# A change to a kernel

A Trainium2 kernel in raw Bass. Each change is traced through the code before it is run; then its result is given, and at the end why.

## The inputs

From the reference program:

~~~python
D_MODEL = 2048
BATCH = 1
SEQ = 256
DEPTH = 1
CHUNK = 64
Q_BLOCK = 128
MEM_LEN = 256
EPS = 1e-6
CONV_WIDTH = 1024
SHORT_CONV_K = 3
DIFF_HEADS = 8
DIFF_QK_DIM = 64
DIFF_V_DIM = 2 * DIFF_QK_DIM
DIFF_QK_WIDTH = DIFF_HEADS * 2 * DIFF_QK_DIM
DIFF_WIDTH = DIFF_HEADS * DIFF_V_DIM
CROSS_HEADS = 4
CROSS_HEAD_DIM = 256
CROSS_WIDTH = CROSS_HEADS * CROSS_HEAD_DIM
N_BRANCH = 3
D_FF = 5632
FFN_CONV_K = 3
IN_SPLITS = (CONV_WIDTH, CONV_WIDTH, CONV_WIDTH, DIFF_QK_WIDTH, DIFF_QK_WIDTH, DIFF_WIDTH, CROSS_WIDTH)
IN_WIDTH = sum(IN_SPLITS)
IN_OFFSETS = tuple(int(o) for o in np.cumsum(IN_SPLITS)[:-1])
kernel_name = "hybrid_gated_conv_diffattn_memxattn_block"
_drawn_inputs = setup_inputs
def setup_inputs(seed: int = 0) -> dict:
    key = jax.random.key(seed)
    ks = jax.random.split(key, 26)
    def nrm(k, shape, scale):
        return jax.random.normal(k, shape, jnp.float32) * scale
    def gain(k, shape):
        return 1.0 + 0.05 * jax.random.normal(k, shape, jnp.float32)
    L, D = DEPTH, D_MODEL
    return {
        "x": nrm(ks[0], (BATCH, SEQ, D), 1.0),
        "mem": nrm(ks[1], (BATCH, MEM_LEN, D), 1.0),
        "g_mix_pre": gain(ks[2], (L, D)),
        "w_in": nrm(ks[3], (L, D, IN_WIDTH), D ** -0.5),
        "w_gate": nrm(ks[4], (L, D, N_BRANCH * D), D ** -0.5),
        "b_gate": nrm(ks[5], (L, N_BRANCH * D), 0.02),
        "conv_w": nrm(ks[6], (L, SHORT_CONV_K, CONV_WIDTH), SHORT_CONV_K ** -0.5),
        "w_conv_out": nrm(ks[7], (L, CONV_WIDTH, D), CONV_WIDTH ** -0.5),
        "lambda_q1": nrm(ks[8], (L, DIFF_QK_DIM), 0.1),
        "lambda_k1": nrm(ks[9], (L, DIFF_QK_DIM), 0.1),
        "lambda_q2": nrm(ks[10], (L, DIFF_QK_DIM), 0.1),
        "lambda_k2": nrm(ks[11], (L, DIFF_QK_DIM), 0.1),
        "g_diff_sub": gain(ks[12], (L, DIFF_V_DIM)),
        "w_diff_out": nrm(ks[13], (L, DIFF_WIDTH, D), DIFF_WIDTH ** -0.5),
        "g_mem": gain(ks[14], (L, D)),
        "w_mem_kv": nrm(ks[15], (L, D, 2 * CROSS_WIDTH), D ** -0.5),
        "w_cross_out": nrm(ks[16], (L, CROSS_WIDTH, D), CROSS_WIDTH ** -0.5),
        "w_o": nrm(ks[17], (L, D, D), D ** -0.5),
        "g_mix_post": gain(ks[18], (L, D)),
        "g_ffn_pre": gain(ks[19], (L, D)),
        "w_up": nrm(ks[20], (L, D, 2 * D_FF), D ** -0.5),
        "ffn_conv_w": nrm(ks[21], (L, FFN_CONV_K, 2 * D_FF), FFN_CONV_K ** -0.5),
        "w_down": nrm(ks[22], (L, D_FF, D), D_FF ** -0.5),
        "g_ffn_post": gain(ks[23], (L, D)),
    }
def setup_inputs(seed=0):
    import zlib
    import numpy as np
    out = dict(_drawn_inputs(seed))
    spreads = {}
    factors = {'b_gate': 8.0, 'lambda_k1': 8.0, 'lambda_q2': 8.0, 'g_mem': 8.0}
    for name, (base, spread) in spreads.items():
        noise = np.random.default_rng([zlib.crc32(name.encode()), seed]).standard_normal(out[name].shape)
        drawn = base * np.exp(spread * noise) if base else spread * noise
        out[name] = __import__('jax').numpy.asarray(drawn.astype(out[name].dtype))
    for name, factor in factors.items():
        out[name] = (out[name] * factor).astype(out[name].dtype)
    return out
~~~

## The kernel

This version passes the check below. Parts that the changes do not touch are left out, as marked.

~~~python
from contextlib import ExitStack
import concourse.bass as bass
from concourse import mybir
F32 = mybir.dt.float32
F32R = mybir.dt.float32r
ALU = mybir.AluOpType
ACT = mybir.ActivationFunctionType
AX = mybir.AxisListType
P = 128
NT = 2
TOK = NT * P
CW = 512
BPC = CW // P
KB = 2
RING = 4
EPS = 1e-6
LAMBDA_INIT = 0.8 - 0.6 * 1.0
AHEAD = 1
MID = [(0, 0), (0, 1), (0, 2), (0, 3), (1, 0), (1, 1), (1, 2), (1, 3)]
# ... lines 20 to 26 stand in the diff
                       g_ffn_pre, w_up, ffn_conv_w, w_down, g_ffn_post, out):
    D = x.shape[2]
    CONV = conv_w.shape[2]
    FF = w_down.shape[1]
    CROSS = w_cross_out.shape[1]
    DIFF = w_diff_out.shape[1]
    DH, DQK = 8, 64
    CH, CHD = 4, CROSS // 4
    DK = D // P
    HK = CONV // P
    FK = FF // P
    NCH = D // CW
    NUP = FF // CW
    GATE_OF = (0, 2, 1)
    assert x.shape[1] == TOK and mem.shape[1] == TOK and DIFF == DH * P and CONV == DIFF == CROSS
# ... lines 42 to 47 left out
    TI = {p: k for k, p in enumerate(turned)}
# ... lines 49 to 61 left out
    G_UNITS = 11
# ... lines 63 to 66 left out
    N_DN = N_UP + 2 * NUP * CB
# ... lines 68 to 70 left out
    E_DN = E_UP + NUP
    with ExitStack() as ctx:
# ... lines 73 to 77 left out
        RA = CONST + CONST_SIZE
# ... lines 79 to 136 left out
        g_last = at("g_last", RA + 16 * K, [P, D])
# ... lines 138 to 208 left out
        S_hi = [at(f"S_hi{f}", o, [P, 4, KB, P], F32R) for f, (o, _) in enumerate(S_AT)]
        whole = [at(f"whole{f}", o, [P, 2 * KB, TOK]) for f, (o, _) in enumerate(S_AT)]
        S_lo = [at(f"S_lo{f}", o, [P, 4, KB, P], F32R) for f, (_, o) in enumerate(S_AT)]
        S_sum = [at(f"S_sum{f}", o, [P, 4, KB, P]) for f, (_, o) in enumerate(S_AT)]
# ... lines 213 to 219 left out
        PS = ctx.enter_context(nc.psum_tensor("PS", [P, 8, CW], F32))
# ... lines 221 to 229 left out
        bias_in, xres_in, gpost_in, glast_in = (sem(n) for n in ("bias_in", "xres_in", "gpost_in", "glast_in"))
# ... lines 231 to 269 left out
        silu_done, prod_done, act_hi_done, act_lo_done = (sem(n) for n in ("silu_done", "prod_done", "act_hi_done", "act_lo_done"))
        down_first = sem("down_first")
        s_sums, s_hi_done, s_ready = sem("s_sums"), sem("s_hi_done"), sem("s_ready")
        b_sums, q_copied, folds, added = (sem(n) for n in ("b_sums", "q_copied", "folds", "added"))
        down_sq, down_y, down_sum, out_ready, out_stored = (sem(n) for n in ("down_sq", "down_y", "down_sum", "out_ready", "out_stored"))
# ... lines 275 to 278 left out
        def p_table():
            u = 0
            for b in [(c, i) for c in range(3) for i in range(CB)] + [(3, i) for i in range(4)]:
                p_unit[b] = u
                p_loads.append(b)
                u += 1
            for c in PAIRS:
# ... lines 286 to 288 left out
                u += G_UNITS
                for b in [(c, i) for i in range(2, CB)] + [(c + 1, 2), (c + 1, 3)]:
                    p_unit[b] = u
                    p_loads.append(b)
                    u += 1
            for i in range(4, CB):
                p_unit[NP - 1, i] = u
                p_loads.append((NP - 1, i))
# ... lines 297 to 299 left out
        p_at = {b: k for k, b in enumerate(p_loads)}
        def p_passed(c, u):
            if u == G_UNITS - 1:
# ... lines 303 to 315 left out
            return side[c if c == PAIRS[0] else PAIRS[1]]
        def raw_base(k, n):
            return 16 * len(range((RING_LOADS + k) % RING, RING_LOADS, RING)) + 4 * (n - N_BR)
        def cols(w, k0, c0):
            return w[0, k0 * P:(k0 + KB) * P, bass.ds(c0, CW)].rearrange("(c p) n -> p c n", p=P)
        mix_order = ([(0, i) for i in range(CB - KB)] + [(1, i) for i in range(CB - KB)]
                     + [(c, i) for c in range(2) for i in range(CB - KB, CB)])
        def mix_block(c, i):
            return mix_order[CB * c + i] if c < 2 else (c, i)
        def gate_slot(j):
            return gate_conv[:, bass.ds(BPC * j, BPC), :]
        def value_slot(j):
            return value_conv[:, bass.ds(BPC * j, BPC), :]
        def gate_block(j, b):
# ... lines 330 to 342 stand in the diff
        for p in range(2):
            for b in PRE[p]:
                unit[b] = u
                loads.append(b)
                freed[b] = (dve_at, 0, u + 1)
                u, dve_at = u + 1, dve_at + 1
            for f in range(QUADS[p]):
                g = QUADS[0] * p + f
                at_group[p, f] = u
                b11, b12, b21, b22 = (2 * p, 2 * f), (2 * p + 1, 2 * f), (2 * p, 2 * f + 1), (2 * p + 1, 2 * f + 1)
                s1, s4, s7, s9 = INNER[p][f]
                loads += [b11, b12, s1, b22, s4, s7, b21, s9]
                for b, place, du in ((s1, 2, 1), (s4, 7, 4), (b22, 9, 6), (s7, 10, 7), (b21, 12, 8), (s9, 13, 9)):
                    freed[b] = (dve_at + place, 0, u + du + 1)
                freed[b11], freed[b12] = (dve_at + 1, 1, 4 * g + 1), (dve_at + 3, 1, 4 * g + 2)
# ... lines 358 to 368 stand in the diff
                freed[b] = (dve_at, 0, u + 1)
                u, dve_at = u + 1, dve_at + 1
        UNITS = u
        raw_slot, landed_at, before = {}, {}, {}
        held, filled = [None] * RING, [0] * RING
        for k, b in enumerate(loads):
            r = k if k < RING else min(range(RING), key=lambda r: freed[held[r]][0])
            before[b] = (0, k - RING + 1) if k < RING else freed[held[r]][1:]
            held[r] = b
            filled[r] += 1
            raw_slot[b], landed_at[b] = r, raw_base(r, N_DN) + 16 * filled[r]
        assert sorted(loads) == [(c, i) for c in range(NCH) for i in range(DB)]
        def last_group(p):
            return N_DN + at_group[p, QUADS[p] - 1]
        def C_bank(c, t):
            return PS[:, 2 * (c % 2) + t, :]
        Q1, Q5, Q6, Q7 = (PS[:, 4 + k, :] for k in range(4))
        def y_chunk(c, t):
            return y_down[:, t, c * CW:(c + 1) * CW]
        @block.sync
        def _(sp):
# ... lines 390 to 396 left out
            def constants():
# ... lines 398 to 403 left out
                for n, l in enumerate((lambda_q1, lambda_k1, lambda_q2, lambda_k2)):
# ... lines 405 to 423 left out
            def proj_load(c, i):
# ... lines 425 to 427 left out
                elif k >= RING:
# ... lines 429 to 434 left out
            def side_load(c, k):
# ... lines 436 to 438 left out
                elif c == PAIRS[1]:
# ... lines 440 to 443 left out
            for c in range(3):
                for i in range(CB):
# ... lines 446 to 450 left out
                    elif c == 0 and i < NCH:
# ... lines 452 to 545 left out
                        if jp is not None and i < P // SQ:
                            move_squares(jp, half, i)
            up_step(0, None)
            up_step(1, 0)
            with sp.Fori(2, NUP) as j:
                up_step(j, j - 1)
            for k, (c, i) in enumerate(loads):
                by_sum, count = before[c, i]
                if by_sum:
                    sp.wait_ge(b_sums, count)
                else:
                    sp.wait_ge(lo_ready, N_DN + count)
                r = raw_slot[c, i]
                sp.dma_start(raw[r][:], cols(w_down, i * KB, c * CW)).then_inc(raw_in[r], 16)
                if k < P // SQ:
# ... lines 561 to 567 stand in the diff
                for g in range(NCH):
                    sp.wait_ge(out_ready, NCH * t + g + 1)
                    sp.dma_start(out[0, t * P:(t + 1) * P, g * CW:(g + 1) * CW],
                                 y_down[:, t, g * CW:(g + 1) * CW]).then_inc(out_stored, 16)
            sp.wait_ge(out_stored, 16 * NT * NCH)
        @block.gpsimd
        def _(pool):
            nc.gpsimd.memset(ident[:], 0.0).then_inc(zero_ready, 1)
            nc.gpsimd.memset(minus_half[:], -0.5).then_inc(zero_ready, 1)
            pool.wait_ge(zero_ready, 2)
            nc.gpsimd.affine_select(out=ident[:], in_=ident[:], compare_op=ALU.not_equal, fill=1.0, base=0,
                                    pattern=[[-1, P]], channel_multiplier=1).then_inc(ident_ready, 1)
            rms_count = [0]
            def rms(dst, sums, width, n=NT):
                nc.gpsimd.tensor_scalar(mean_sq[:, 0:n], sums, 1.0 / width, EPS, ALU.mult, ALU.add).then_inc(rms_mean, 1)
# ... lines 583 to 632 left out
            def head_norm(h):
                pool.wait_ge(d_sq, h + 1)
                pool.sem_inc(norm_pace, 1)
                nc.gpsimd.tensor_scalar(ms_o[:], sq_o[:], 1.0 / P, EPS, ALU.mult, ALU.add).then_inc(d_ms, 1)
# ... lines 637 to 655 left out
        def _(act):
            act.dma_start(gmem_rows[0:DK, :], g_mem[0].rearrange("(b p) -> b p", p=P)).then_inc(gmem_in, 16)
            act.sem_inc(down_sq, AHEAD)
# ... lines 659 to 678 left out
            def row_squares(n, src, dst, t):
                if n:
                    act.wait_ge(squares, n)
                nc.scalar.activation(junk_wide[:], src[:, t, :], ACT.Square, accum_out=dst[:, t:t + 1]).then_inc(squares, 1)
# ... lines 683 to 687 left out
            def after_projection(c):
# ... lines 689 to 697 left out
                elif name == "dv":
                    evacuate(c, n_end, v_tok[:, :, s], r_x)
                elif name == "cc":
# ... lines 701 to 703 left out
                elif name != "cv":
# ... lines 705 to 853 left out
            def branch_step(r, j, jp):
                q = NCH * r + j
                n = N_BR + SB * q
                for i in range(SB):
# ... lines 858 to 863 left out
                    if i == 0 and not (first and r == 0) and (first or r < 2):
                        act.wait_ge(d_o, q)
                        for t in range(NT):
                            last = nc.scalar.activation(p_diff[:, t, 0:P], PS[:, 5, t * P:(t + 1) * P], ACT.Square,
# ... lines 868 to 886 left out
                    if r < 2:
                        if i == 4:
                            act.wait_ge(d_top, q + 1)
                            for t, (s0, s1) in enumerate(((0, P), (P, 3 * P))):
# ... lines 891 to 905 left out
            def mix_squares(c):
                act.wait_ge(block_done, N_O + CB * (c + 1) + (CB - KB if c == 0 else 0))
                for t in range(NT):
                    if c or t:
                        act.wait_ge(mix_sq, NT * c + t)
                    nc.scalar.activation(junk[:], ACC[c % 2][:, t, :], ACT.Square,
# ... lines 912 to 929 left out
            def last_squares(t):
# ... lines 931 to 935 left out
                nc.scalar.activation(junk[:], ACC[1][:, t, :], ACT.Square, accum_out=sq_part[:, t, NCH - 1:NCH]).then_inc(mix_sq, 1)
            def new_squares(t):
                act.wait_ge(x_new, NCH * (t + 1))
                act.wait_ge(mix_sq, NT * NCH + t)
                nc.scalar.activation(junk_wide[:], x_res[:, t, :], ACT.Square, accum_out=sq_h2[:, t:t + 1]).then_inc(mix_sq, 1)
# ... lines 941 to 994 left out
            def value_done(j, i):
                if i == 3:
                    up_first_tap(j, 1, value_block)
                if i == 7:
                    act.wait_ge(prod_done, AHEAD + j + 1)
                    if not isinstance(j, int):
                        act.sem_inc(act_pace, 1)
                    nc.scalar.activation(act_hi[:, bass.ds(BPC * j, BPC), :], value_slot(j), ACT.Copy).then_inc(act_hi_done, 1)
            def up_step(j, jp):
# ... lines 1004 to 1006 left out
                else:
                    for i in range(CB):
                        split(n, i)
                        gate_done(jp, i)
                for i in range(CB):
                    split(n, CB + i)
                    if jp is not None:
                        value_done(jp, i)
                    if i == 2:
                        up_evacuate(j, 0)
            up_step(0, None)
            with act.Fori(1, NUP) as j:
                up_step(j, j - 1)
            def down_squares(c):
# ... lines 1021 to 1027 stand in the diff
                nc.scalar.activation(w_hi[(n - N_DN) % RING][:], src[:], ACT.Copy).then_inc(hi_ready, 1)
            def down_split(b, n=None):
                r = raw_slot[b]
                act.wait_ge(raw_in[r], landed_at[b])
                down_hi(N_DN + unit[b] if n is None else n, raw[r])
            def left_hi(f):
                act.wait_ge(s_sums, 5 * (f + 1))
                nc.scalar.activation(S_hi[f][:], S_sum[f][:], ACT.Copy).then_inc(s_hi_done, 1)
            def summed_hi(n, k, src):
                act.wait_ge(b_sums, k)
                down_hi(n, src)
            def seven(p, f):
                n, k = N_DN + at_group[p, f], 4 * (QUADS[0] * p + f)
                s1, s4, s7, s9 = INNER[p][f]
                down_split((2 * p, 2 * f), n)
# ... lines 1043 to 1058 stand in the diff
                    act.wait_ge(block_done, n + 1)
                    nc.scalar.activation(y_chunk(2 * p, 0), Q1, ACT.Copy).then_inc(q_copied, 1)
                summed_hi(n + 10, k + 4, B_sum)
# ... lines 1062 to 1082 stand in the diff
                down_split(b)
            down_squares(2)
            for t in range(NT):
                if t == 0:
                    act.wait_ge(down_first, 1)
                else:
                    act.wait_ge(block_done, N_DN + UNITS)
                act.wait_ge(down_sq, AHEAD + NT * (NCH - 1) + t)
                nc.scalar.activation(y_chunk(NCH - 1, t), C_bank(NCH - 1, t), ACT.Square,
                                     accum_out=sq_part2[:, t, NCH - 1:NCH]).then_inc(down_sq, 1)
        @block.vector
        def _(dve):
            def split(n, i, inc=1):
                dve.wait_ge(hi_ready, n + i + 1)
                nc.vector.tensor_tensor(w_lo[i % RING][:], raw[i % RING][:], w_hi[i % RING][:].bitcast(F32),
                                        ALU.subtract).then_inc(lo_ready, inc)
            def prepare(G, g, src, gains, hi, lo, blocks=range(BPC)):
                for b in blocks:
# ... lines 1101 to 1103 left out
                    last = nc.vector.scalar_tensor_tensor(out=lo[:, kb, :], in0=src[:, b, :], scalar=gains[:, kb:kb + 1],
                                                          in1=hi[:, kb, :].bitcast(F32), op0=ALU.mult, op1=ALU.subtract)
                    if b % KB == KB - 1:
                        last.then_inc(prep_lo, 1)
            dve.sem_inc(prod_done, AHEAD)
            dve.sem_inc(act_lo_done, AHEAD)
# ... lines 1110 to 1113 left out
            def constants():
# ... lines 1115 to 1118 left out
                nc.vector.tensor_scalar(g_sub[:], vecs[:, NV - 1:NV], 1.0 - LAMBDA_INIT, None, ALU.mult).then_inc(const_ready, 1)
                dve.wait_ge(lam_in, 64)
                nc.vector.tensor_tensor(lam_prod[:], lam_rows[:, 0:4:2, :], lam_rows[:, 1:4:2, :], ALU.mult).then_inc(lam_mul, 1)
                dve.wait_ge(lam_mul, 1)
                nc.vector.tensor_reduce(lam_dots[:], lam_prod[:], AX.X, ALU.add).then_inc(lam_dot, 1)
            def middle_tap(k, dst, taps):
                dve.wait_ge(tap0, conv_count(k) + 1)
                for b in range(BPC):
                    last = nc.vector.scalar_tensor_tensor(out=dst[:, b, 1:TOK], in0=proj_ch[:, b, 0:TOK - 1], scalar=taps(1, b),
                                                          in1=dst[:, b, 1:TOK], op0=ALU.mult, op1=ALU.add)
                last.then_inc(tap1, 1)
            def last_tap(k, dst, taps):
                dve.wait_ge(tap1, conv_count(k) + 1)
                for b in range(BPC):
                    last = nc.vector.scalar_tensor_tensor(out=dst[:, b, 2:TOK], in0=proj_ch[:, b, 0:TOK - 2], scalar=taps(0, b),
                                                          in1=dst[:, b, 2:TOK], op0=ALU.mult, op1=ALU.add)
# ... lines 1135 to 1137 left out
            def evacuate_conv(c):
# ... lines 1139 to 1141 left out
                for t in range(NT):
                    for b in range(BPC):
                        w = slice(b * P, (b + 1) * P)
                        last = nc.vector.scalar_tensor_tensor(out=proj_stage[:, :, b, t, :], in0=p_bank(c)[:, t, w].rearrange("p (m n) -> p m n", n=SQ),
                                                              scalar=r_x[:, t:t + 1], in1=cc_sb[:, t, w].rearrange("p (m n) -> p m n", n=SQ),
                                                              op0=ALU.mult, op1=ALU.mult)
# ... lines 1148 to 1162 left out
            def after_projection(c, i):
# ... lines 1164 to 1167 left out
                if i == 4 and name == "cb":
                    dve.wait_ge(turned_done, TI[proj[c]] + 1)
                    dve.wait_ge(turned_read, CONVS.index(("cv", 1)) + 1)
                    nc.vector.tensor_tensor(y_tmp[:], proj_ch[:], convT[:, s, :], ALU.mult).then_inc(turned_read, 1)
# ... lines 1172 to 1189 left out
            def token_sums():
# ... lines 1191 to 1194 left out
                nc.vector.tensor_tensor(T_whole[:], hT_hi[:, 0:2 * KB, :].bitcast(F32), hT_lo[:, 0:2 * KB, :].bitcast(F32), ALU.add).then_inc(t_sums, 1)
                dve.wait_ge(t_sums, 1)
                nc.vector.tensor_tensor(T_sum[:, 0, :, :], a21, a22, ALU.add).then_inc(t_sums, 1)
# ... lines 1198 to 1202 left out
            def proj_step(c, i):
# ... lines 1204 to 1242 left out
                if 0 <= h < CH:
                    if i == 3:
# ... lines 1245 to 1250 left out
                        nc.vector.tensor_scalar(neg_top[:, 0, :], top[:, 0, :], -CHD ** -0.5, None, ALU.mult).then_inc(x_top, 1)
                    if i == 5:
# ... lines 1253 to 1255 left out
                        for t in range(NT):
                            for kb in range(NT):
                                last = nc.vector.tensor_scalar(p_stage[:, :, NT * t + kb, :],
                                                               p_cross[:, t, kb * P:(kb + 1) * P].rearrange("p (m n) -> p m n", n=SQ),
                                                               inv_e[:, 0, t:t + 1], None, ALU.mult)
# ... lines 1261 to 1277 left out
            def proj_group(c):
# ... lines 1279 to 1291 left out
                elif g == 1:
                    dve.wait_ge(block_done, p_end(3))
                else:
                    dve.wait_ge(lo_ready, p_group[c - 2] + G_UNITS)
# ... lines 1296 to 1319 left out
                nc.vector.tensor_tensor(p_bank(c + 1)[:, 0, :], p_bank(c)[:, 1, :], q5[:], ALU.add).then_inc(p_folds, 1)
# ... lines 1321 to 1326 left out
                nc.vector.tensor_tensor(p_bank(c + 1)[:, 1, :], p_bank(c)[:, 1, :], q5[:], ALU.add).then_inc(p_folds, 1)
# ... lines 1328 to 1353 left out
            def gate_product(r, jp, q_prev):
# ... lines 1355 to 1357 left out
                for t in range(NT):
                    dst = merged[:, t, bass.ds(jp * CW, CW)] if first else gated[:, t, :]
                    last = nc.vector.scalar_tensor_tensor(out=dst, in0=gate_tanh[:, t, :], scalar=1.0, in1=ACC[1][:, t, :],
                                                          op0=ALU.add, op1=ALU.mult)
                last.then_inc(evacuated[1], 1)
                if not first:
# ... lines 1364 to 1367 left out
                    if r == 2:
                        for t in range(NT):
                            for b in range(BPC):
                                last = nc.vector.tensor_tensor(merge_stage[:, :, b, t, :],
                                                               merged[:, t, bass.ds(jp * CW + b * P, P)].rearrange("p (m n) -> p m n", n=SQ),
                                                               gated[:, t, b * P:(b + 1) * P].rearrange("p (m n) -> p m n", n=SQ), ALU.add)
                        last.then_inc(gated_sum, 1)
                    else:
                        nc.vector.tensor_tensor(m, m, gated[:], ALU.add).then_inc(gated_sum, 1)
# ... lines 1377 to 1382 left out
            def merge_lo(j, src):
                dve.wait_ge(mix_hi, j + 1)
                nc.vector.scalar_tensor_tensor(out=mixT_lo[:, bass.ds(BPC * j, BPC), :].rearrange("p a t -> p (a t)"),
                                               in0=src.rearrange("p a t -> p (a t)"), scalar=0.5,
                                               in1=mixT_hi[:, bass.ds(BPC * j, BPC), :].bitcast(F32).rearrange("p a t -> p (a t)"),
                                               op0=ALU.mult, op1=ALU.subtract).then_inc(turned_read, 1)
            def branch_step(r, j, rp, jp):
                q = NCH * r + j
                n = N_BR + SB * q
                for i in range(SB):
# ... lines 1393 to 1399 left out
                    if i == 2 and rp is not None and rp < 2:
# ... lines 1401 to 1403 left out
                        for t in range(NT):
                            last = nc.vector.tensor_scalar(o_stage[:, :, bass.ds(jp, 1), t, :].rearrange("p m h n -> p m (h n)"),
                                                           PS[:, 5, t * P:(t + 1) * P].rearrange("p (m n) -> p m n", n=SQ),
                                                           r_o[:, t:t + 1], None, ALU.mult)
                        last.then_inc(d_on, 1)
                    if isinstance(j, int):
# ... lines 1410 to 1414 left out
                        if (r, j, i) in ((1, 1, 11), (2, 0, 8)):
                            dve.wait_ge(d_hi, r)
                            s = slice(NCH * (r - 1), NCH * r)
                            nc.vector.scalar_tensor_tensor(out=y_diff_lo[:, s, :].rearrange("p a t -> p (a t)"), in0=o_turned.rearrange("p a t -> p (a t)"),
                                                           scalar=g_sub[:, 0:1], in1=y_diff_hi[:, s, :].bitcast(F32).rearrange("p a t -> p (a t)"),
                                                           op0=ALU.mult, op1=ALU.subtract).then_inc(d_lo, 1)
                    if r < 2:
                        if i == 3:
# ... lines 1423 to 1429 left out
                            nc.vector.tensor_scalar(neg_top[:], top[:], -DQK ** -0.5, None, ALU.mult).then_inc(d_top, 1)
                        if i == 5:
# ... lines 1432 to 1434 left out
                            nc.vector.tensor_scalar(lam_inv[:], inv_e[:, :, 1], minus_lam[:, 0:1], None, ALU.mult).then_inc(d_inv, 1)
                            dve.wait_ge(d_inv, 2 * q + 2)
                            for t, (s0, s1) in enumerate(((0, P), (P, 3 * P))):
                                last = nc.vector.tensor_scalar(p_diff[:, 1, s0:s1], p_diff[:, 1, s0:s1], lam_inv[:, t:t + 1], None, ALU.mult)
                            last.then_inc(d_scaled, 1)
                            dve.wait_ge(d_scaled, q + 1)
                            for b, t in enumerate((0, 1, 1)):
                                p0, p1 = (p_diff[:, m, b * P:(b + 1) * P].rearrange("p (m n) -> p m n", n=SQ) for m in range(2))
                                last = nc.vector.scalar_tensor_tensor(out=a_stage[:, :, b, :], in0=p0, scalar=inv_e[:, t, 0:1], in1=p1,
                                                                      op0=ALU.mult, op1=ALU.add)
# ... lines 1445 to 1452 left out
                    if i == 11:
# ... lines 1454 to 1457 left out
                        for t in range(NT):
                            last = nc.vector.scalar_tensor_tensor(out=gate_pre[:, t, :], in0=ACC[0][:, t, :], scalar=r_x[:, t:t + 1],
                                                                  in1=bias_bc[:], op0=ALU.mult, op1=ALU.add)
# ... lines 1461 to 1472 left out
            def mix_out(c):
# ... lines 1474 to 1476 left out
                for t in range(NT):
                    s = slice(c * CW, (c + 1) * CW)
                    last = nc.vector.tensor_tensor(y_mix[:, t, s], ACC[c % 2][:, t, :], g_post[:, s], ALU.mult)
# ... lines 1480 to 1503 left out
            def up_tap(j, half, dst, m, done):
                for b in range(BPC):
                    d = dst(j, b)
                    last = nc.vector.scalar_tensor_tensor(out=d[:, 2 - m:TOK], in0=turned_ch[:, b, 0:TOK - 2 + m],
                                                          scalar=up_taps[:, m, bass.ds(half * FK + BPC * j + b, 1)],
                                                          in1=d[:, 2 - m:TOK], op0=ALU.mult, op1=ALU.add)
# ... lines 1510 to 1519 left out
            def value_done(j, i):
                if i == 2:
                    up_turn(j, 1)
                if i == 4:
                    dve.wait_ge(tap0, 2 * j + 4)
                    up_tap(j, 1, value_block, 1, tap1)
                if i == 5:
                    dve.wait_ge(tap1, 2 * j + 4)
                    up_tap(j, 1, value_block, 0, up_conv)
                if i == 6:
                    dve.wait_ge(up_conv, 2 * j + 2)
                    dve.wait_ge(silu_done, j + 1)
                    nc.vector.tensor_tensor(value_slot(j), gate_slot(j), value_slot(j), ALU.mult).then_inc(prod_done, 1)
                if i == 7:
                    dve.wait_ge(act_hi_done, j + 1)
                    nc.vector.tensor_tensor(act_lo[:, bass.ds(BPC * j, BPC), :], value_slot(j),
                                            act_hi[:, bass.ds(BPC * j, BPC), :].bitcast(F32), ALU.subtract).then_inc(act_lo_done, 1)
            def last_out(t):
                s = slice((NCH - 1) * CW, NCH * CW)
                dve.wait_ge(mix_sq, NT * (NCH - 1) + 1 + t)
                nc.vector.tensor_reduce(sq_mix[:, t:t + 1], sq_part[:, t, :], AX.X, ALU.add).then_inc(mix_sum, 1)
                nc.vector.tensor_tensor(y_mix[:, t, s], ACC[1][:, t, :], g_post[:, s], ALU.mult).then_inc(mix_last, 1)
            def new_x(t, g):
# ... lines 1543 to 1547 left out
                nc.vector.scalar_tensor_tensor(out=x_res[:, t, s], in0=y_mix[:, t, s], scalar=r_mix[:, t:t + 1],
                                               in1=x_res[:, t, s], op0=ALU.mult, op1=ALU.add).then_inc(x_new, 1)
            def middle_lo(p):
                t, g = MID[p]
                dve.wait_ge(mid_hi, p + 1)
                for b in range(BPC):
                    k, s = BPC * g + b, slice(t * P, (t + 1) * P)
                    last = nc.vector.scalar_tensor_tensor(out=h2_lo[:, k, s], in0=MID_T[p][:, b, :], scalar=g_ffn_v[:, k:k + 1],
                                                          in1=h2_hi[:, k, s].bitcast(F32), op0=ALU.mult, op1=ALU.subtract)
# ... lines 1557 to 1587 left out
                nc.vector.tensor_copy(sq_mix[:], sq_h2[:]).then_inc(h2_sq, 1)
            def up_step(j, jp):
                n = N_UP + 2 * CB * j
                if jp is None:
                    middle()
                else:
                    for i in range(CB):
                        split(n, i)
                        gate_done(jp, i)
                for i in range(CB):
                    split(n, CB + i)
                    if jp is not None:
                        value_done(jp, i)
            up_step(0, None)
# ... lines 1602 to 1608 stand in the diff
            def left_sums(f):
                a11, a12, a21, a22 = (whole[f][:, KB * k:KB * k + KB, t * P:(t + 1) * P] for t in range(NT) for k in range(2))
                k = slice(2 * KB * f, 2 * KB * (f + 1))
                dve.wait_ge(block_done, N_DN)
                nc.vector.tensor_tensor(whole[f][:], act_hi[:, k, :].bitcast(F32), act_lo[:, k, :].bitcast(F32), ALU.add).then_inc(s_sums, 1)
                dve.wait_ge(s_sums, 5 * f + 1)
                nc.vector.tensor_tensor(S_sum[f][:, 0, :, :], a21, a22, ALU.add).then_inc(s_sums, 1)
                nc.vector.tensor_tensor(S_sum[f][:, 2, :, :], a11, a21, ALU.subtract).then_inc(s_sums, 1)
                dve.wait_ge(s_sums, 5 * f + 2)
                nc.vector.tensor_tensor(S_sum[f][:, 1, :, :], S_sum[f][:, 0, :, :], a11, ALU.subtract).then_inc(s_sums, 1)
                dve.wait_ge(s_sums, 5 * f + 4)
                nc.vector.tensor_tensor(S_sum[f][:, 3, :, :], a12, S_sum[f][:, 1, :, :], ALU.subtract).then_inc(s_sums, 1)
            def left_lo(f):
                dve.wait_ge(s_hi_done, f + 1)
                nc.vector.tensor_tensor(S_lo[f][:], S_sum[f][:], S_hi[f][:].bitcast(F32), ALU.subtract).then_inc(s_ready, 1)
            def down_lo(n, src):
                dve.wait_ge(hi_ready, n + 1)
                nc.vector.tensor_tensor(w_lo[(n - N_DN) % RING][:], src[:], w_hi[(n - N_DN) % RING][:].bitcast(F32), ALU.subtract).then_inc(lo_ready, 1)
            def down_split(b):
                down_lo(N_DN + unit[b], raw[raw_slot[b]])
# ... lines 1629 to 1631 left out
                dve.wait_ge(raw_in[raw_slot[b]], landed_at[b])
            def fold(p):
                q1, w, v, x = y_chunk(2 * p, 0), y_chunk(2 * p, 1), y_chunk(2 * p + 1, 0), y_chunk(2 * p + 1, 1)
                dve.wait_ge(q_copied, p + 1)
                dve.wait_ge(block_done, last_group(p) + 6)
                if p:
                    dve.wait_ge(block_done, last_group(p) + G_UNITS)
                nc.vector.tensor_tensor(v, Q6, q1, ALU.add).then_inc(folds, 1)
                dve.wait_ge(folds, 4 * p + 1)
                nc.vector.tensor_tensor(w, Q7, v, ALU.add).then_inc(folds, 1)
                nc.vector.tensor_tensor(v, Q5, v, ALU.add).then_inc(folds, 1)
                dve.wait_ge(folds, 4 * p + 2)
                nc.vector.tensor_tensor(x, Q5, w, ALU.add).then_inc(folds, 1)
            def add(c, done):
                dve.wait_ge(folds, 4 * (c // 2) + 4)
                dve.wait_ge(block_done, done)
                for t in range(NT):
                    last = nc.vector.tensor_tensor(C_bank(c, t), C_bank(c, t), y_chunk(c, t), ALU.add)
                last.then_inc(added, 1)
            def seven(p, f):
                n = N_DN + at_group[p, f]
                s1, s4, s7, s9 = INNER[p][f]
                b11, b12, b21, b22 = (raw[raw_slot[b]] for b in ((2 * p, 2 * f), (2 * p + 1, 2 * f), (2 * p, 2 * f + 1), (2 * p + 1, 2 * f + 1)))
                T3 = w_sum[(n + 3 - N_DN) % RING]
                down_lo(n, b11)
                landed((2 * p + 1, 2 * f))
                if p == 0 and f == 0:
                    dve.wait_ge(up_conv, 2 * NUP)
                else:
                    q, e = (p, f - 1) if f else (p - 1, QUADS[0] - 1)
                    dve.wait_ge(lo_ready, N_DN + at_group[q, e] + G_UNITS)
                difference(B_sum, b12, b11)
# ... lines 1664 to 1671 stand in the diff
                down_lo(n + 2, B_sum)
                dve.wait_ge(lo_ready, n + 3)
                difference(B_sum, b22, B_sum)
                down_lo(n + 3, T3)
# ... lines 1676 to 1682 stand in the diff
                dve.wait_ge(lo_ready, n + 6)
# ... lines 1684 to 1717 stand in the diff
                seven(1, f)
            for i, b in enumerate(POST[1]):
                down_split(b)
                if i == 3:
                    fold(1)
                    add(3, last_group(1) + G_UNITS)
            add(2, N_DN + unit[2, DB - 1] + 1)
            down_out(2)
            dve.wait_ge(down_y, NCH - 1)
            for t in range(NT):
                c = slice((NCH - 1) * CW, NCH * CW)
                dve.wait_ge(down_sq, AHEAD + NT * (NCH - 1) + t + 1)
                nc.vector.tensor_reduce(sq_down[:, t:t + 1], sq_part2[:, t, :], AX.X, ALU.add).then_inc(down_sum, 1)
                nc.vector.tensor_tensor(y_down[:, t, c], C_bank(NCH - 1, t), g_last[:, c], ALU.mult).then_inc(down_y, 1)
                dve.wait_ge(rms_ready, 6 + t)
                for g in range(NCH):
                    if g == NCH - 1:
                        dve.wait_ge(down_y, NCH + t)
                    s = slice(g * CW, (g + 1) * CW)
                    nc.vector.scalar_tensor_tensor(out=y_down[:, t, s], in0=y_down[:, t, s], scalar=r_out[:, t:t + 1],
                                                   in1=x_res[:, t, s], op0=ALU.mult, op1=ALU.add).then_inc(out_ready, 1)
        @block.tensor
        def _(pe):
# ... lines 1741 to 1965 left out
            def by_tile(n, a_hi, a_lo, acc, ready, after):
                for t in range(NT):
                    s = slice(t * P, (t + 1) * P)
                    for i in range(CB):
# ... lines 1970 to 1980 left out
                        elif i == CB - 1:
# ... lines 1982 to 2021 left out
            with pe.Fori(1, NUP) as j:
# ... lines 2023 to 2031 left out
            def down_multiply(b, tiles=range(NT), wait=True, count=True):
                (cc, i), n = b, N_DN + unit[b]
                if wait:
                    pe.wait_ge(lo_ready, n + 1)
                for c in range(KB):
                    k, first = KB * i + c, b in FIRST
                    b_hi, b_lo = w_hi[(n - N_DN) % RING][:, c, :], w_lo[(n - N_DN) % RING][:, c, :]
                    for t in tiles:
                        s = slice(t * P, (t + 1) * P)
                        nc.tensor.matmul(C_bank(cc, t), act_hi[:, k, s], b_hi, start=first and c == 0, stop=False, skip_group_check=not first)
                        nc.tensor.matmul(C_bank(cc, t), act_hi[:, k, s], b_lo, start=False, stop=False, skip_group_check=not first)
                        last = nc.tensor.matmul(C_bank(cc, t), act_lo[:, k, s], b_hi, start=False, stop=c == KB - 1, skip_group_check=not first)
                if count:
                    last.then_inc(block_done, 1)
                return last
            def seven(p, f):
                n = N_DN + at_group[p, f]
                s1, s4, s7, s9 = INNER[p][f]
# ... lines 2050 to 2052 left out
                if f == 0:
                    if p == 0:
                        pe.wait_ge(up_out, 2 * NUP)
                    else:
                        pe.wait_ge(down_y, 2)
                if p == 0:
                    pe.wait_ge(act_lo_done, AHEAD + s1[1] // 2 + 1)
                down_multiply(s1)
                if p == 0:
                    pe.wait_ge(s_ready, f + 1)
                product(n + 2, Q5, S_hi[f][:, 0, :, :], S_lo[f][:, 0, :, :], f == 0)
                product(n + 3, Q7, S_hi[f][:, 2, :, :], S_lo[f][:, 2, :, :], f == 0)
                down_multiply(s4)
                product(n + 5, Q6, S_hi[f][:, 1, :, :], S_lo[f][:, 1, :, :], f == 0)
                product(n + 6, C_bank(1, 0), S_hi[f][:, 3, :, :], S_lo[f][:, 3, :, :])
                down_multiply(s7)
                product(n + 8, C_bank(0, 0), block(act_hi, 1, 0), block(act_lo, 1, 0))
                down_multiply(s9)
                product(n + 10, C_bank(0, 1), block(act_hi, 1, 1), block(act_lo, 1, 1))
            pe.wait_ge(up_out, 2 * NUP - 1)
            for b in PRE[0]:
                pe.wait_ge(act_lo_done, AHEAD + b[1] // 2 + 1)
# ... lines 2075 to 2089 stand in the diff
                down_multiply(b)
            pe.wait_ge(added, 3)
            for t in range(NT):
                for b in POST[1][RING:]:
                    last = down_multiply(b, (t,), t == 0, t == 1)
                if t == 0:
                    last.then_inc(down_first, 1)
_INS = ['x', 'mem', 'g_mix_pre', 'w_in', 'w_gate', 'b_gate', 'conv_w', 'w_conv_out', 'lambda_q1', 'lambda_k1',
        'lambda_q2', 'lambda_k2', 'g_diff_sub', 'w_diff_out', 'g_mem', 'w_mem_kv', 'w_cross_out', 'w_o',
        'g_mix_post', 'g_ffn_pre', 'w_up', 'ffn_conv_w', 'w_down', 'g_ffn_post']
def kernel(**inputs):
    import numpy as _np
    import concourse.bacc as _bacc
    from concourse import mybir as _mybir
# ... lines 2104 to 2106 left out
    for name in _INS:
        a = _np.ascontiguousarray(inputs[name])
        arrays[f"in_{name}_dram"] = a
        args.append(nc.dram_tensor(f"in_{name}_dram", a.shape, _mybir.dt.from_np(a.dtype), kind="ExternalInput").ap())
# ... lines 2111 to 2114 left out
~~~

## The check

Each version is built for the chip and then run in the instruction-level simulator with its race detector on. The run must end, and the outputs must be finite and agree with the reference within bounds. A version can fail by a data race, a semaphore race, a deadlock, NaN or inf, wrong values, a read of memory that it has not written, or a refusal by the build. The simulator fills memory that was never written with NaN and refuses most reads of bytes that still belong to an earlier tile.

## Change 1, to the kernel above

~~~diff
--- before.py
+++ after.py
@@ -20,7 +20,7 @@
 SQ = 32
 WARM = 6
 PLAIN = 1
-QUADS = (3, 4)
+QUADS = (4, 4)
 def build_block_kernel(nc, x, mem, g_mix_pre, w_in, w_gate, b_gate, conv_w, w_conv_out,
                        lambda_q1, lambda_k1, lambda_q2, lambda_k2, g_diff_sub, w_diff_out,
                        g_mem, w_mem_kv, w_cross_out, w_o, g_mix_post,
@@ -330,13 +330,13 @@
             return gate_conv[:, bass.ds(BPC * j + b, 1), :].rearrange("p a t -> p (a t)")
         def value_block(j, b):
             return value_conv[:, bass.ds(BPC * j + b, 1), :].rearrange("p a t -> p (a t)")
-        PRE = ([(0, i) for i in range(6, 18)], [(2, i) for i in range(8, 12)])
-        INNER = (([(1, i) for i in range(6, 10)], [(0, 20), (0, 21), (1, 10), (1, 11)], [(1, i) for i in range(14, 18)]),
+        PRE = ([(0, i) for i in range(8, 18)], [(2, i) for i in range(8, 12)])
+        INNER = (([(1, i) for i in range(8, 12)], [(0, 18), (0, 19), (1, 12), (1, 13)], [(0, 20), (0, 21), (1, 14), (1, 15)],
+                  [(1, i) for i in range(16, 20)]),
                  ([(3, i) for i in range(8, 12)], [(2, i) for i in range(12, 16)], [(3, i) for i in range(12, 16)],
                   [(2, 16), (2, 17), (3, 16), (3, 17)]))
-        BETWEEN = (([(0, 18), (0, 19)], [(1, 12), (1, 13)], []), ([], [], [], []))
-        POST = ([(1, i) for i in range(18, 22)], [(2, i) for i in range(18, 22)] + [(3, i) for i in range(18, 22)])
-        FIRST = {(0, 6), (1, 6), (2, 8), (3, 8)}
+        POST = ([(1, 20), (1, 21)], [(2, i) for i in range(18, 22)] + [(3, i) for i in range(18, 22)])
+        FIRST = {(0, 8), (1, 8), (2, 8), (3, 8)}
         unit, at_group = {}, {}
         loads, freed = [], {}
         u = dve_at = 0
@@ -358,11 +358,6 @@
                 for b, du in ((s1, 1), (s4, 4), (s7, 7), (s9, 9)):
                     unit[b] = u + du
                 u, dve_at = u + G_UNITS, dve_at + 15
-                for b in BETWEEN[p][f]:
-                    unit[b] = u
-                    loads.append(b)
-                    freed[b] = (dve_at, 0, u + 1)
-                    u, dve_at = u + 1, dve_at + 1
             for b in POST[p]:
                 unit[b] = u
                 loads.append(b)
@@ -561,7 +556,7 @@
                     move_squares(NUP - 1, 0, k)
                 elif 5 <= k < 5 + P // SQ:
                     move_squares(NUP - 1, 1, k - 5)
-                if k == 34:
+                if k == 30:
                     sp.wait_ge(block_done, N_DN)
                     sp.dma_start(g_last[:], g_ffn_post[0, :].partition_broadcast(P)).then_inc(glast_in, 16)
             for t in range(NT):
@@ -1021,7 +1016,7 @@
                 act.wait_ge(added, (1, 2, 4)[c])
                 for t in range(NT):
                     act.wait_ge(down_sq, AHEAD + NT * c + t)
-                    nc.scalar.activation(y_chunk(c, t), C_bank(c, t), ACT.Square,
+                    nc.scalar.activation((Q5, Q7)[t] if c == 0 else y_chunk(c, t), C_bank(c, t), ACT.Square,
                                          accum_out=sq_part2[:, t, c:c + 1]).then_inc(down_sq, 1)
             def down_hi(n, src):
                 act.wait_ge(block_done, n - RING + 1)
@@ -1043,16 +1038,16 @@
                 if p == 1 and f == 0:
                     down_squares(1)
                 down_split(s1)
-                if p == 0 and f == 0:
-                    value_done(NUP - 1, 7)
-                elif p == 0:
-                    left_hi(f)
                 summed_hi(n + 2, k + 1, B_sum)
                 summed_hi(n + 3, k + 2, w_sum[(n + 3 - N_DN) % RING])
                 down_split(s4)
                 summed_hi(n + 5, k + 3, B_sum)
                 down_split((2 * p + 1, 2 * f + 1), n + 6)
                 down_split(s7)
+                if p == 0 and f == 0:
+                    value_done(NUP - 1, 7)
+                elif p == 0 and f < 3:
+                    left_hi(f + 1)
                 down_split((2 * p, 2 * f + 1), n + 8)
                 down_split(s9)
                 if f == QUADS[p] - 1:
@@ -1062,21 +1057,19 @@
             for i, b in enumerate(PRE[0]):
                 down_split(b)
                 gate_done(NUP - 1, i)
-                value_done(NUP - 1, i - 5 if i - 5 < 7 else -1)
+                value_done(NUP - 1, i - 4)
                 if i == 4:
                     left_hi(0)
+                if i == 8:
+                    left_hi(1)
             for f in range(QUADS[0]):
                 seven(0, f)
-                for b in BETWEEN[0][f]:
-                    down_split(b)
             for b in POST[0]:
                 down_split(b)
             for i, b in enumerate(PRE[1]):
                 down_split(b)
                 if i == 0:
                     down_squares(0)
-                if i == 1:
-                    left_hi(3)
             for f in range(QUADS[1]):
                 seven(1, f)
             for b in POST[1]:
@@ -1602,7 +1595,8 @@
             with dve.Fori(1, NUP) as j:
                 up_step(j, j - 1)
             def down_out(c):
-                dve.wait_ge(down_sq, AHEAD + NT * (c + 1))
+                if c:
+                    dve.wait_ge(down_sq, AHEAD + NT * (c + 1))
                 for t in range(NT):
                     last = nc.vector.tensor_tensor(y_chunk(c, t), C_bank(c, t), g_last[:, c * CW:(c + 1) * CW], ALU.mult)
                 last.then_inc(down_y, 1)
@@ -1664,8 +1658,8 @@
                 if p == 1 and f == 0:
                     down_out(1)
                 down_split(s1)
-                if p == 0 and f:
-                    left_lo(f)
+                if p == 0 and f == 0:
+                    left_lo(1)
                 landed((2 * p + 1, 2 * f + 1))
                 dve.wait_ge(block_done, n + 3 - RING + 1)
                 difference(T3, b22, b12)
@@ -1676,7 +1670,9 @@
                 down_split(s4)
                 down_lo(n + 5, B_sum)
                 if p == 0 and f == 0:
-                    value_done(NUP - 1, 7)
+                    value_done(NUP - 1, 6)
+                elif p == 0 and f < 3:
+                    left_sums(f + 1)
                 down_lo(n + 6, b22)
                 down_split(s7)
                 landed((2 * p, 2 * f + 1))
@@ -1684,34 +1680,33 @@
                 difference(B_sum, b21, B_sum)
                 down_lo(n + 8, b21)
                 down_split(s9)
+                if p == 0 and f == 0:
+                    value_done(NUP - 1, 7)
+                elif p == 0 and f < 3:
+                    left_lo(f + 1)
                 down_lo(n + 10, B_sum)
             for i, b in enumerate(PRE[0]):
                 down_split(b)
                 gate_done(NUP - 1, i)
-                value_done(NUP - 1, i - 5 if i - 5 < 7 else -1)
+                value_done(NUP - 1, i - 4)
                 if i == 3:
                     left_sums(0)
-                if i == 6:
+                if i == 5:
                     left_lo(0)
+                if i == 7:
+                    left_sums(1)
             for f in range(QUADS[0]):
                 seven(0, f)
-                for i, b in enumerate(BETWEEN[0][f]):
-                    down_split(b)
-                    if i == 0:
-                        left_sums(f + 1)
             fold(0)
             for b in POST[0]:
                 down_split(b)
-            add(0, last_group(0) + G_UNITS)
             dve.wait_ge(glast_in, 16)
             for i, b in enumerate(PRE[1]):
                 down_split(b)
                 if i == 0:
-                    left_sums(3)
-                if i == 1:
+                    add(0, last_group(0) + G_UNITS)
+                    dve.wait_ge(added, 1)
                     down_out(0)
-                if i == 2:
-                    left_lo(3)
                 if i == 3:
                     add(1, N_DN + unit[POST[0][-1]] + 1)
             for f in range(QUADS[1]):
@@ -2075,15 +2070,12 @@
                 down_multiply(b)
             for f in range(QUADS[0]):
                 seven(0, f)
-                for b in BETWEEN[0][f]:
-                    pe.wait_ge(act_lo_done, AHEAD + b[1] // 2 + 1)
-                    down_multiply(b)
             for b in POST[0]:
                 down_multiply(b)
             pe.wait_ge(down_y, 1)
+            pe.wait_ge(down_sq, AHEAD + NT)
             for b in PRE[1]:
                 down_multiply(b)
-            pe.wait_ge(s_ready, 4)
             for f in range(QUADS[1]):
                 seven(1, f)
             for b in POST[1][:RING]:
~~~

### Trace

1. The hunks, in order.
- `QUADS` (3,4) becomes (4,4); touches `at_group`, `k`, `S_AT` index f=3 in pair 0.
- `PRE[0]` has 10 blocks, `INNER[0]` 4 groups, `BETWEEN` goes, `POST[0]` has 2 blocks, `FIRST` moves to i=8.
- The `BETWEEN` unit loop goes.
- `g_last` load moves from k=34 to k=30 (`glast_in`).
- `down_squares(0)` writes Q5, Q7 (banks 5, 7: `Q1, Q5, Q6, Q7 = PS[:, 4+k]` gives Q1=4, Q5=5, Q6=6, Q7=7).
- ACT `seven`: `value_done(…,7)` and `left_hi(f+1)` move after `down_split(s7)`.
- ACT main: offset i-4, `left_hi(1)` at i=8, `left_hi(3)` leaves `PRE[1]`.
- `down_out(0)` loses its `down_sq` wait.
- DVE `seven`: `left_lo(1)`, `value_done` 6 and 7, `left_sums(f+1)`, `left_lo(f+1)` move.
- DVE main: offsets; `add(0)` and `down_out(0)` move to `PRE[1]` i=0.
- PE: `down_sq` wait added, `s_ready` 4 and the `BETWEEN` waits removed.

2. Coverage. Chunk 0: quads 0-7, PRE 8-17, inner 18-21. Chunk 1: quads 0-7, inner 8-19, POST 20, 21. All 22 blocks each, so the assert holds. Units relative to N_DN: PRE[0] 0-9, groups at 10, 21, 32, 43, POST[0] 54, 55, PRE[1] 56-59, groups at 60, 71, 82, 93. First writes into the banks are (0,8) and s1=(1,8), both in `FIRST`.

3. Last up chunk, j=10. ACT `value_done(i-4)` with i up to 9 reaches 5: tap at i=7. DVE: turn at i=6, taps at i=8, 9; step 6 after `down_lo(n+5)`, n=10. ACT step 7 follows hi of unit 17 and needs `prod_done`, raised after lo of unit 15, which needs only hi 15. DVE step 7 follows lo of unit 19. `act_lo_done` then reaches AHEAD+11=12. DVE `wait_ge(up_conv, 22)` in seven(0,0) is met by the tap at i=9. No cycle here.

4. Readers of `act` chunk 10 (blocks 20, 21). PE waits `act_lo_done >= 1 + s1[1]//2 + 1`: f=0 gives 6, f=1 s1=(0,18) gives 11, f=2 s1=(0,20) gives 12, f=3 gives 10. f=0 reads blocks 8-11 (chunks 4, 5) under a wait for chunk 4 only, but PRE block 17 already needed 10, chunks through 8. f=1 reads chunks 9 and 6. f=2 reads chunk 10 under 12. POST (1,20) comes after that wait. Covered.

5. `left_*` chain. `left_sums(1)` at DVE i=7, `left_hi(1)` at ACT i=8 needs `s_sums` 10, `left_lo(1)` in seven(0,0). `left_sums(0)` i=3, hi i=4, lo i=5. For f=1, 2: sums after lo n+5, `left_hi` after hi n+7, `left_lo` after lo n+9. `s_ready` 3 and 4 come within groups 1 and 2; PE needs f+1 in group f. The removed `s_ready` 4 is replaced by the f=3 wait. Counts increase in order 0..3. The addresses in `S_AT` are left out, so overlap of S[1..3] with `gate_conv`, `value_conv` or `g_last` at the new times cannot be traced. `left_sums(1)` now runs before the last `value_done` steps; S[3] is now written near unit 37, close to the `g_last` load at k=30.

6. `g_last` load. Loads: 0-9 PRE, 10-17 group 0, 18-25 group 1, 26-33 group 2; k=30 is s4 of group 2. Its `before` wait is on a slot freed inside group 2, so DVE has passed `value_done(7)` in group 0. Before, k=34 fell in group 2 as well (12+8+2+8+2=32). Ordered after the convolution buffers' last read.

7. Fold of pair 0. DVE: `fold(0)` waits `q_copied` 1 and `block_done` 43+6; Q5, Q7, Q6 are products n+2, n+3, n+5, done by count n+6. It writes v, w, x from Q6, Q7, Q5. Meanwhile PE writes banks 0-3 only. Q1 copy writes `y_chunk(0,0)`.

8. `add(0)` waits `folds` 4 and `block_done` 54, then updates banks 0, 1. Then `dve.wait_ge(added, 1)`, then `down_out(0)` reads banks 0, 1 and writes `y_chunk(0,t)`; the own-engine wait orders it after the add. It follows `glast_in` 16.

9. ACT `down_squares(0)` at `PRE[1]` i=0 does `act.wait_ge(added, 1)`, then t=0 waits `down_sq` 1 (preset), and reads `C_bank(0,0)` = bank 0, writing Q5. Q5 and Q7 writes come after `added` 1, which comes after `folds` 4, so the fold's reads are over. PE rewrites Q5 in seven(1,0) after `down_sq` 3. Those accesses are ordered.

10. Does anything order ACT's reads of banks 0, 1 against DVE's reads in `down_out(0)`? Both start on `added >= 1`. ACT beforehand does `down_split((2,8))`, hi of unit 56, which DVE's lo of unit 56 needed before `add(0)`, so ACT sits at the `added` wait when it fires. DVE's wait `down_sq >= AHEAD + 2` is now under `if c:` and skipped for c=0. ACT reads bank 0 then bank 1, all 128 partitions; DVE reads bank 0 then bank 1. No semaphore lies between them. The Trainium skill, page "PSUM — Partial Sum Buffer", states that two engines on one bank and quadrant at once collide, a ScalarE read with a VectorE read included, with wrong data for readers. The change removed the write conflict on `y_chunk` by redirecting the output, but the shared bank read remains, and both are released by the same increment.

11. PE after POST[0]: waits `down_y` 1 and `down_sq` 3, then multiplies unit 56 into banks 0 and 1. DVE lo 56 precedes `add(0)`, which needs `folds` 4 and `block_done` 54; hi 56 needs `block_done` 53. ACT hi 57 follows the squares. `add(1)` at i=3 waits count 56; lo 59 needs hi 59, needing `block_done` 56. No cycle. `down_out(1)` keeps its wait at 5.

12. Operand legality: ACT reading PSUM and writing fp32 PSUM in another bank is allowed; Q5 is [128,512] like `y_chunk`. The `freed` table's `dve_at` offsets within a group are unchanged, and each reload still waits on `lo_ready` or `b_sums`.

13. Weighing. The counts, chains and coverage close without deadlock. The fault the printed lines show is step 10: ACT and DVE read banks 0 and 1 with nothing ordering them, on every schedule, and nearly simultaneous in time. It counts as a PSUM bank conflict. Possible overlaps of the S buffers would also be races, but rest on lines left out. The open doubt is whether a read against a read is flagged by the detector. The forecast is a data race.

Verdict before the run: it fails with a data race (chance of passing: 36 in 100).

### Result

The version failed with a data race.

~~~text
PsumBankConflict: PSUM bank conflict (core 0): Activation READ(PS) and the earlier DVE READ(PS) both use PSUM bank 0, partitions 0-31, and nothing orders them: the earlier instruction is DVE instruction #1441 and engine Activation is only synchronized with DVE instructions through #1440.
Prior Instruction I-6358 : DVE TensorTensor wait:S[added]>=1 out=[dt.float32@y_down_94_set:[[4096, 128], [1, 512]]] in=[dt.float32@PS_set:[[4096, 128], [1, 512]], dt.float32@g_last_95_set:[[2048, 128], [1, 512]]] op=AluOpType.mult 
Current Instruction I-4036 : ACT Activation wait:S[down_sq]>=1 out=[dt.float32@PS_set+2560:[[4096, 128], [1, 512]], dt.float32@sq_part2_81_set:[[8, 128], [1, 1]]] in=[dt.float32@PS_set:[[4096, 128], [1, 512]], 0, 1, 0] func=ActivationFunctionType.Square  update:S[down_sq]++1
~~~

## Trying a fix

Step 10 found this fault: DVE #1441, I-6358, is `down_out(0)` reading bank 0 after `added >= 1`, and I-4036 is ACT's square of it, ordered only through #1440. A repair can order these reads; ACT waiting for `down_y` 1 keeps the early `down_out(0)` that the change wants.

~~~diff
--- before.py
+++ after.py
@@ -1015,4 +1015,6 @@
             def down_squares(c):
                 act.wait_ge(added, (1, 2, 4)[c])
+                if c == 0:
+                    act.wait_ge(down_y, 1)
                 for t in range(NT):
                     act.wait_ge(down_sq, AHEAD + NT * c + t)
~~~

`down_y` 1 is raised by the last read of `down_out(0)`, so both squares follow it. DVE reaches that point needing only hi 56, which ACT issues before the squares, so no cycle forms. `down_y` 2 needs `down_sq` 5, raised after the new wait. PE still waits for `down_sq` 3 before banks 0, 5 and 7 are rewritten. Pair 0's moved buffers ran before the failure; a fault in pair 1 could still be hidden. Chance of passing: 88 in 100.

The patched version passed the check.

The run confirms that ordering ACT's squares after `down_out(0)` removes the conflict, in the simulator and not on a chip. The patch cures the fault and keeps DVE's early start; it gives up the overlap, and ACT's hi 57 now follows `down_out(0)` too. Restoring the `down_sq` wait in `down_out` is another place. The forecast's "needing only hi 56" is false: `block_done` 54 and `glast_in` 16 are waited for too.

## Why change 1 failed

The rule is in the message and in the Trainium skill, "PSUM — Partial Sum Buffer": two engines on one bank and quadrant must be ordered, reads against reads included. Before the change, the `down_sq` wait, value 3 for c=0, held `down_out(0)` until both `Square` activations had read banks 0 and 1.

A chip would be harmed when the reads overlap: that page reports `PSUM_COLLISION` and wrong data for colliding readers (not run here).

The trace in hindsight. Step 10 decided it. The result settles the doubt of step 13: the detector flags a read against a read in PSUM. Step 5 left the `S_AT` addresses open, and step 6's "Ordered after the convolution buffers' last read" rested on the slot choice from `freed`, which is printed: load 30 takes the slot of group 2's `b11` and waits for `b_sums` 9, while the line that raises `b_sums` is left out. The patched version keeps those schedules and k == 30 and passed, so the simulator reports no race there. The trace named no second definite fault, and the run shows none.

To carry over. When a wait between ScalarE and VectorE is dropped because their outputs no longer overlap, check their inputs too: two unordered reads of one PSUM bank and quadrant by two engines can collide.
